# A change to a kernel

A Trainium2 kernel in raw Bass. Each change is traced through the code before it is run; then its result is given, and at the end why.

## The inputs

From the reference program:

~~~python
D_MODEL = 1024
BATCH = 1
SEQ = 1024
DEPTH = 1
D_MIX = D_MODEL
GROUP_WIDTH = D_MIX // 4
BLOCK_Q = 128
SB_HEADS = 4
SB_HEAD_DIM = GROUP_WIDTH // SB_HEADS
DA_HEADS = 4
DA_V_DIM = GROUP_WIDTH // DA_HEADS
DA_QK_DIM = DA_V_DIM // 2
DA_SUBLN_EPS = 1e-5
CONV_WIDTH = 3
RW_HEADS = 4
RW_HEAD_DIM = GROUP_WIDTH // RW_HEADS
RW_DECAY_RANK = 32
RW_A_RANK = 32
RW_GATE_RANK = 64
RW_LN_EPS = 64e-5
REL_BUCKETS = 32
REL_MAX_DIST = 128
N_EXPERTS = 16
N_EXPERT_GROUPS = 4
EXPERTS_PER_GROUP = N_EXPERTS // N_EXPERT_GROUPS
TOP_K = 2
D_EXPERT = 256
LN_EPS = 1e-5
DEEPNORM_ALPHA = (2 * DEPTH) ** 0.25
DEEPNORM_BETA = (8 * DEPTH) ** -0.25
SB_COLS = 3 * GROUP_WIDTH
DA_COLS = 3 * GROUP_WIDTH
SC_COLS = 3 * GROUP_WIDTH
RW_COLS = 3 * GROUP_WIDTH + RW_DECAY_RANK + RW_A_RANK + RW_GATE_RANK
P_IN = SB_COLS + DA_COLS + SC_COLS + RW_COLS
IN_SPLITS = [SB_COLS, SB_COLS + DA_COLS, SB_COLS + DA_COLS + SC_COLS]
kernel_name = 'hybrid_parallel_groups_grouped_moe'
~~~

The reference program's inputs, by name, type and shape:

~~~text
x: float32 [1, 1024, 1024]
w_in: float32 [1, 1024, 3200]
w_out: float32 [1, 1024, 1024]
da_lambda: float32 [1, 4, 32]
da_subln: float32 [1, 64]
sc_conv: float32 [1, 3, 256]
rw_mu: float32 [1, 896]
rw_vecs: float32 [1, 7, 256]
rw_w_up: float32 [1, 32, 256]
rw_a_up: float32 [1, 32, 256]
rw_g_up: float32 [1, 64, 256]
ln_gain: float32 [1, 2, 1024]
ln_bias: float32 [1, 2, 1024]
rel_bias: float32 [32, 4]
router_w: float32 [1024, 16]
router_b: float32 [16]
moe_w_in: float32 [1, 16, 1024, 512]
moe_w_down: float32 [1, 16, 256, 1024]
~~~

## The kernel

This version passes the check below. Parts that the changes do not touch are left out, as marked.

~~~python
import math
from contextlib import ExitStack
import numpy as np
import concourse.bass as bass
from concourse import mybir
F32 = mybir.dt.float32
I32 = mybir.dt.int32
ALU = mybir.AluOpType
ACT = mybir.ActivationFunctionType
AX = mybir.AxisListType
D, T, P = 1024, 1024, 128
KD = D // P
NT = T // P
GW = 256
HD = 64
RW_COLS = 3 * GW + 128
P_IN = 9 * GW + RW_COLS
NE, FE = 16, 256
EPG = 4
ALPHA = 2 ** 0.25
LAM_INIT = 0.8 - 0.6
DECAY = math.exp(-0.5)
NEG = -1e30
BLOCKS = NE + (2 * T - NE) // P
NBP = 32
SB0, DA0, SC0, RW0 = 0, 3 * GW, 6 * GW, 9 * GW
BUCKETS, MAX_DIST = 32, 128
LT5 = 3 * P
RW_SHARE = 1.0
IDENT, SU, UI, SL, ONES, BO, BM, M1, M1T, MB, NEGD, SCANM, NCST = 0, 1, 2, 3, 4, 5, 6, 7, 8, 9, 15, 16, 17
def constants():
    r = np.arange(P)
    row, col = r[:, None], r[None, :]
    c = np.zeros((P, NCST, P), np.float32)
    c[:, IDENT] = row == col
    c[:, SU] = row < col
    c[:, UI] = row <= col
    c[:, SL] = row > col
    c[:, ONES] = 1
    c[:, BO] = row // HD == col // HD
    c[:, BM] = (row // HD == col // HD) / HD
    def level(b):
        return (row // (2 * b) == col // (2 * b)) & (row // b % 2 == 1) & (col // b % 2 == 0)
    c[:, M1] = level(1)
    c[:, M1T] = level(1).T
    for n in range(6):
        c[:, MB + n] = level(2 << n)
    c[:, NEGD] = np.where(row > col, 0.0, NEG)
    c[:, SCANM] = np.broadcast_to(col != 0, (P, P))
    d = 2 * P - 1 - np.arange(LT5)
    n = np.maximum(d, 0)
    nf = np.maximum(n, 1).astype(np.float32)
    big = 16 + (np.log(nf / np.float32(16)) / np.float32(math.log(MAX_DIST / 16)) * np.float32(16)).astype(np.int32)
    bucket = np.where(n < 16, n, np.minimum(big, BUCKETS - 1))
    hot = np.zeros((BUCKETS + 1, LT5), np.float32)
    hot[bucket[d >= 0], np.nonzero(d >= 0)[0]] = 1
    hot[BUCKETS, d < 0] = NEG
    s = np.zeros((P, 64), np.float32)
    s[:, 0:NBP] = np.arange(NBP)
    s[0:32, 32] = -2.0
    s[32:, 32] = -1.0
    s[:, 33], s[:, 34], s[:, 35] = 64e-5, 1e-5, 1.0
    tok = (np.arange(NT)[None, :] * P + r[:, None]).astype(np.int32)
    return {"c_mats": c.reshape(P, NCST * P), "c_hot": hot, "c_small": s, "c_tok": tok}
def layer_kernel(nc, x, w_in, w_out, da_lambda, da_subln, sc_conv, rw_mu, rw_vecs, rw_w_up, rw_a_up, rw_g_up,
# ... lines 66 to 68 left out
    with ctx:
        ctx.enter_context(nc.allow_non_contiguous_dma("small parameter columns"))
        def sb(name, shape, dt=F32):
            return ctx.enter_context(nc.sbuf_tensor(name, shape, dt))
        def sem(name):
            return ctx.enter_context(nc.semaphore(name))
        bias_d = nc.dram_tensor("bias_d", [4, P * LT5], F32)
        x1_d = nc.dram_tensor("x1_d", [T, D], F32)
        y_d = nc.dram_tensor("y_d", [BLOCKS * P, D], F32)
        slot_d = nc.dram_tensor("slot_d", [NBP * P, 1], I32)
        cst = sb("cst", [P, NCST, P])
        small = sb("small", [P, 64])
# ... lines 81 to 93 left out
        stat = sb("stat", [P, 64])
        mixT = sb("mixT", [P, 8, T])
        qk = sb("qk", [P, 8, T])
        vt = sb("vt", [P, NT, 2 * GW])
# ... lines 98 to 101 left out
        def region(at, *dims):
            n = 1
            for d in dims:
                n *= d
            v = arena[:, at:at + n]
            if len(dims) == 2:
                return v.rearrange("p (a b) -> p a b", a=dims[0])
            if len(dims) == 3:
                return v.rearrange("p (a b c) -> p a b c", a=dims[0], b=dims[1])
            return v
        def C(i):
            return cst[:, i, :]
        pz = [ctx.enter_context(nc.psum_tensor(f"pz{i}", [P, 1024], F32)) for i in range(2)]
        pb = [ctx.enter_context(nc.psum_tensor(f"pb{i}", [P, 512], F32)) for i in range(4)]
        bank = [pz[0][:, 0:512], pz[0][:, 512:1024], pz[1][:, 0:512], pz[1][:, 512:1024]] + [b[:, :] for b in pb]
        names = """kk_scale ln_done rw_rstd da_rstd var_ready row_rstd mats_in consts zeroed x_turned xT_ready fill_done fill_evac mix_diff mixed low_exp low_ready aux_done aux_evac
            aux_devac conv_u conv_done sq_ready decay_ready decays bonus_ready rwe_done
            bias_up bias_rows bias_evac bias_st bias_far
            x_init rw_init mean_done centred squared var_done rw_out
            sb_z sb_soft sb_log sb_w da_z da_max da_prob da_attn at_t at_wT at_o at_evac
            da_sq da_ms da_done lam_prod lam_exp rw_fill rw_evac rw_copied rw_vevac
            wout_in op_done op_sum x1_ready x1_st x1_t x1_tev rl_done rl_ev route_exp route_sel cnt_done
            slot_zero slot_sc slot_in gather up_done exp_g gated h_t h_tev down_done y_ev xg_t xg_tev
            fin_ready out_st gb_in ids_ready vchain achain pchain""".split()
        S = {n: sem(n) for n in names}
        x_in = [sem(f"x_in{i}") for i in range(2)]
        w_arr = [sem(f"w_arr{i}") for i in range(4)]
        wv_in = sem("wv_in")
        t5_in = sem("t5_in")
        xr_in = [sem(f"xr_in{i}") for i in range(2)]
        wd_in = [sem(f"wd_in{i}") for i in range(2)]
        we_in = [sem(f"we_in{i}") for i in range(2)]
        xg_in = [sem(f"xg_in{i}") for i in range(2)]
        y_st = [sem(f"y_st{i}") for i in range(2)]
        yg_in = [sem(f"yg_in{i}") for i in range(2)]
        block = ctx.enter_context(nc.Block())
        xT = region(0, KD, T)
        wring = region(8192, 4, KD, P)
        xs = region(12288, 2, T)
        wv = region(12288, KD, 512)
        tiles = []
# ... lines 143 to 150 left out
        NTILE, V_AT = len(tiles), 13
        NFILL = 2 * NTILE + NT
        rw_order = [6, 2, 3, 0, 1, 4, 5]
        def fill_of(t):
            return 2 * t + (NT if t >= V_AT else 0)
# ... lines 156 to 167 left out
        NCONST = 17
# ... lines 169 to 174 left out
        KEYS = ["LT", "L", "RbT", "AkT", "RkT", "AkV"]
# ... lines 176 to 186 left out
        NRW = len(rw_fills)
# ... lines 188 to 191 left out
        def da_logits(it, m):
            i = items[it][1]
            c0 = 512 * (it % 2) if i < 4 else 0
            return pz[m][:, c0:c0 + (i + 1) * P]
        items = [("sb", i, hh) for i in range(NT) for hh in range(4)] + [("da", i, hh) for i in range(NT) for hh in range(4)]
        NI, NSB = len(items), len(items) // 2
        turn_at, halves = [], 0
        for _, i, _ in items:
            turn_at.append(halves)
            halves += 1 + i // 4
        def evacuator(g):
            return "act" if rw_fills[g][2] in ("Ta", "Tb", "Tk", "Tv", "AkV", "U", "Y") else "dve"
        evacs = {e: [sum(evacuator(f) == e for f in range(g + 1)) for g in range(NRW)] for e in ("act", "dve")}
        def rw_operands(g):
            m, h, key = rw_fills[g]
            lev = int(key[-1]) if key[-1].isdigit() else 0
            need = {"AkV": "AkT", "U": "XT5", "RP": "U", "NG": "U", "S0": "NG", "S1": "S0", "Y": "S0"}.get(key)
            if key[0] == "W":
                need = f"X{lev - 1}" if lev else "LT"
            elif key[0] == "X":
                need = f"W{lev}"
            return max(g - 2, at[m, h, need] if need else 0)
        def parts(it):
            return 1 + items[it][1] // 4
        def make_plan():
            lanes = {}
            HOP = 0.15
            def add(eng, step, cost, *deps):
                lanes.setdefault((eng, step[0]), []).append((step, cost, [d for d in deps if d]))
            def vec(n):
                return 0.06 + n / 960
            def sca(n):
                return 0.2 + n / 1200
# ... lines 225 to 298 left out
        x1 = region(0, NT, T)
        gb = qk[:, 0:4, :]
# ... lines 301 to 308 left out
        xg = [mixT[:, i, :] for i in range(2)]
        xgT = [mixT[:, 2 + i, :].rearrange("p (k t) -> p k t", k=KD) for i in range(2)]
        yb = [mixT[:, 4 + i, :] for i in range(2)]
        hb = [mixT[:, 6, i * 512:i * 512 + 256] for i in range(2)]
        eb = [mixT[:, 6, i * 512 + 256:i * 512 + 512] for i in range(2)]
        hTb = [mixT[:, 7, i * 256:(i + 1) * 256].rearrange("p (k t) -> p k t", k=2) for i in range(2)]
        slots = sb("slots", [P, 2, NT], I32)
        gates = sb("gates", [P, 2, NT])
        ids = sb("ids", [P, NBP], I32)
        slot_tok = sb("slot_tok", [P, NBP], I32)
        @block.sync
        def _(sp):
            const = S["consts"]
            sp.dma_start(cst[:, :, :], c_mats.rearrange("p (i c) -> p i c", c=P)).then_inc(S["mats_in"], 16)
            def load_w(t):
                if t >= 4:
                    sp.wait_ge(S["fill_done"], fill_of(t - 4) + 2)
                c0 = tiles[t][0]
                sp.dma_start(wring[:, t % 4], w_in[0, :, c0:c0 + P].rearrange("(k p) c -> p k c", p=P)).then_inc(w_arr[t % 4], 16)
            for i in range(NT):
# ... lines 329 to 331 left out
                if i < 4:
                    load_w(i)
            sp.dma_start(small[:, :], c_small).then_inc(const, 16)
            sp.dma_start(tok[:, :], c_tok).then_inc(const, 16)
            sp.dma_start(mu[:, :], rw_mu.rearrange("o (j p) -> p (o j)", p=P)).then_inc(const, 16)
# ... lines 337 to 349 left out
                sp.dma_start(subg[HD * h:HD * h + HD, :], da_subln.rearrange("o p -> p o")).then_inc(const, 16)
            sp.wait_ge(S["x_turned"], 16)
            sp.dma_start(wv[:, :, 0:GW], w_in[0, :, SB0 + 2 * GW:SB0 + 3 * GW].rearrange("(k p) c -> p k c", p=P)).then_inc(wv_in, 16)
            sp.dma_start(wv[:, :, GW:], w_in[0, :, DA0 + 2 * GW:DA0 + 3 * GW].rearrange("(k p) c -> p k c", p=P)).then_inc(wv_in, 16)
            for t in range(4, NTILE):
                if t == 6:
                    sp.wait_ge(S["bias_evac"], 4)
                    sp.dma_start(bias_d[:, :].rearrange("h (p m) -> p h m", p=P), brows).then_inc(S["bias_st"], 16)
                load_w(t)
            sp.wait_ge(S["bias_st"], 16)
            sp.wait_ge(S["fill_done"], 2 * V_AT + NT)
            for h in range(4):
                src = bass.AP(bias_d, h * P * LT5 + P - 1, [[LT5 - 1, P], [1, 2 * P]])
                sp.dma_start(t5[:, h, :], src).then_inc(t5_in, 16)
            sp.wait_ge(S["sb_z"], NSB)
            for n, g in enumerate((ln_gain, ln_bias)):
                for l in range(2):
                    sp.dma_start(gb[:, 2 * l + n, :], g[0, l, :].partition_broadcast(P)).then_inc(S["gb_in"], 16)
            sp.wait_ge(S["rw_out"], 1)
            sp.dma_start(wout, w_out[0].rearrange("(k p) n -> p k n", p=P)).then_inc(S["wout_in"], 16)
            sp.wait_ge(S["da_z"], 2 * (NI - NSB))
            for i in range(NT):
                if i >= 2:
                    sp.wait_ge(S["op_sum"], i - 1)
                sp.dma_start(xr[:, i % 2], x[0, i * P:(i + 1) * P, :]).then_inc(xr_in[i % 2], 16)
                if i >= 1:
                    sp.wait_ge(S["x1_ready"], i)
                    sp.dma_start(x1_d[(i - 1) * P:i * P, :], x1[:, i - 1, :]).then_inc(S["x1_st"], 16)
            sp.wait_ge(S["x1_ready"], NT)
            sp.dma_start(x1_d[(NT - 1) * P:, :], x1[:, NT - 1, :]).then_inc(S["x1_st"], 16)
            sp.wait_ge(S["ids_ready"], 1)
            for b in range(BLOCKS):
                e = sp.value_load(ids[0:1, b:b + 1], min_val=0, max_val=NE - 1)
                if b >= 2:
                    sp.wait_ge(S["up_done"], b - 1)
                sp.dma_start(weu[b % 2], moe_w_in[0, bass.ds(e, 1), :, :].rearrange("o (k p) n -> p (o k) n", p=P)).then_inc(we_in[b % 2], 16)
                if b >= 2:
                    sp.wait_ge(S["down_done"], b - 1)
                sp.dma_start(wed[b % 2], moe_w_down[0, bass.ds(e, 1), :, :].rearrange("o (k p) n -> p (o k) n", p=P)).then_inc(wd_in[b % 2], 16)
                if b >= 2:
                    sp.wait_ge(S["y_ev"], 2 * (b - 1))
                    sp.dma_start(y_d[(b - 2) * P:(b - 1) * P, :], yb[b % 2]).then_inc(y_st[b % 2], 16)
            for b in (BLOCKS - 2, BLOCKS - 1):
                sp.wait_ge(S["y_ev"], 2 * (b + 1))
                sp.dma_start(y_d[b * P:(b + 1) * P, :], yb[b % 2]).then_inc(y_st[b % 2], 16)
            for i in range(NT):
                sp.wait_ge(S["fin_ready"], i + 1)
                sp.dma_start(out[0, i * P:(i + 1) * P, :], x1[:, i, :]).then_inc(S["out_st"], 16)
            sp.wait_ge(S["out_st"], 16 * NT)
        @block.gpsimd
        def _(pool):
            pool.memset(rw[:, :, 0:1], 0.0)
            pool.memset(ids[:, :], 0).then_inc(S["zeroed"], 1)
            pool.wait_ge(S["zeroed"], 1)
            pool.dma_start(slot_d[:, :].rearrange("(b p) o -> p (b o)", p=P), ids[:, :]).then_inc(S["slot_zero"], 16)
            for m, s in enumerate(rw_order):
                pool.wait_ge(S["fill_evac"], 2 * (m + 1))
                if m >= 4:
                    pool.wait_ge(S["mixed"], m - 3)
                pool.tensor_tensor(mixT[:, m % 4, :], rw[:, s, 0:T], rw[:, s, 1:T + 1], ALU.subtract).then_inc(S["mix_diff"], 1)
            pool.wait_ge(S["fill_evac"], 26)
            for j in range(2):
                pool.tensor_tensor(sc[:, 2 + j, :], sc[:, 2 + j, :], sc[:, 4 + j, :], ALU.mult).then_inc(S["conv_u"], 1)
            for m in range(NT // 2):
                for h in range(2):
                    pool.wait_ge(S["rw_evac"], evacs["dve"][at[m, h, "L"]])
                    idb = C(IDENT).unsqueeze(1).to_broadcast([P, 4, P])
                    cb = cbs[h]
                    pool.tensor_tensor(cb["X"], cb["X"], idb, ALU.add)
                    pool.tensor_tensor(cb["XT"], cb["LT"], C(M1T).unsqueeze(1).to_broadcast([P, 4, P]), ALU.mult).then_inc(S["pchain"], 1)
                    pool.wait_ge(S["pchain"], 2 * m + h + 1)
                    pool.tensor_tensor(cb["XT"], cb["XT"], idb, ALU.add).then_inc(S["rw_init"], 1)
            pool.wait_ge(S["ids_ready"], 1)
            pool.wait_ge(S["slot_zero"], 16)
            for i in range(NT):
                for s in range(2):
                    pool.indirect_dma_start(slot_d[:, :], bass.IndirectOffsetOnAxis(ap=slots[:, s, i:i + 1], axis=0),
                                            tok[:, i:i + 1], None).then_inc(S["slot_sc"], 16)
            pool.wait_ge(S["slot_sc"], 16 * 2 * NT)
            pool.dma_start(slot_tok[:, :], slot_d[:, :].rearrange("(b p) o -> p (b o)", p=P)).then_inc(S["slot_in"], 16)
            pool.wait_ge(S["slot_in"], 16)
            pool.wait_ge(S["x1_st"], 16 * NT)
            for b in range(BLOCKS):
                if b >= 2:
                    pool.wait_ge(S["xg_t"], b - 1)
                pool.indirect_dma_start(xg[b % 2], None, x1_d[:, :],
                                        bass.IndirectOffsetOnAxis(ap=slot_tok[:, b:b + 1], axis=0)).then_inc(xg_in[b % 2], 16)
            nst = [(BLOCKS + 1) // 2, BLOCKS // 2]
            for i in range(2):
                pool.wait_ge(y_st[i], 16 * nst[i])
            for i in range(NT):
                if i >= 2:
                    pool.wait_ge(S["fin_ready"], i - 1)
                for s in range(2):
                    pool.indirect_dma_start(mixT[:, 2 * (i % 2) + s, :], None, y_d[:, :],
                                            bass.IndirectOffsetOnAxis(ap=slots[:, s, i:i + 1], axis=0)).then_inc(yg_in[i % 2], 16)
        @block.scalar
        def _(act):
            nc.scalar.preload_act_table_set("natural_log_exp_and_others")
            A = nc.scalar.activation
            act.wait_ge(S["consts"], 16 * NCONST)
            act.wait_ge(S["lam_prod"], 1)
            A(lam[:, 2:4], lam[:, 0:2], ACT.Exp).then_inc(S["lam_exp"], 1)
            def evac(n):
                kind, t, half = fills[n]
                act.wait_ge(S["fill_done"], n + 1)
                src = bank[4 + n % 4]
                if kind == "v":
                    A(vt[:, t, :], src, ACT.Copy).then_inc(S["fill_evac"], 1)
                else:
                    if t == V_AT and half == 0:
                        act.wait_ge(S["bias_st"], 16)
                    if n == NFILL - 8:
                        act.wait_ge(S["rwe_done"], 1)
                    A(tiles[t][1][:, half * 512:(half + 1) * 512], src, ACT.Copy, scale=tiles[t][2]).then_inc(S["fill_evac"], 1)
            for n in range(NFILL):
                evac(n)
                if n == 15:
                    act.wait_ge(S["mixed"], 1)
                    A(rw[0:32, 6, 1:T + 1], rw[0:32, 6, 1:T + 1], ACT.Exp, scale=-2.0)
                    A(rw[64:128, 6, 1:T + 1], rw[64:128, 6, 1:T + 1], ACT.Exp, scale=-1.0).then_inc(S["low_exp"], 1)
                if n == 18:
                    act.wait_ge(S["mixed"], 7)
                    for a in range(12):
# ... lines 474 to 476 left out
                        if what < 2:
                            A(dst, bank[a % 4], ACT.Exp, bias=stat[:, 2 * what + j:2 * what + j + 1], scale=-1.0).then_inc(S["aux_evac"], 1)
                        else:
                            A(dst, bank[a % 4], ACT.Copy).then_inc(S["aux_evac"], 1)
                if n == 29:
                    act.wait_ge(S["aux_devac"], 4)
                    A(S2, S2, ACT.Ln).then_inc(S["ln_done"], 1)
                    act.wait_ge(S["ln_done"], 1)
                    A(S2, S2, ACT.Exp, scale=-0.5).then_inc(S["kk_scale"], 1)
                if n == 28:
                    act.wait_ge(S["decay_ready"], 1)
# ... lines 488 to 493 left out
            def soft(it):
                n, p = (items[it][1] + 1) * P, it % 2
                act.wait_ge(S["sb_z"], it + 1)
                if it >= 2:
                    act.wait_ge(S["sb_log"], it - 1)
                A(bufE[p][:, 0:n], pz[p][:, 0:n], ACT.Abs).then_inc(S["achain"], 1)
                links[0] += 2
                act.wait_ge(S["achain"], links[0] - 1)
                A(bufE[p][:, 0:n], bufE[p][:, 0:n], ACT.Exp, scale=-1.0).then_inc(S["achain"], 1)
                act.wait_ge(S["achain"], links[0])
                A(bufE[p][:, 0:n], bufE[p][:, 0:n], ACT.Ln, bias=1.0).then_inc(S["sb_soft"], 1)
            def probs(it, m):
                _, i, _ = items[it]
                n, p = (i + 1) * P, it % 2
                act.wait_ge(S["da_max"], 2 * (it - NSB) + m + 1)
                act.wait_ge(S["at_t"], turn_at[it - 1])
                A((bufS, bufE)[m][p][:, 0:n], da_logits(it, m), ACT.Exp, bias=stat[:, 16 + 4 * p + m:17 + 4 * p + m],
                  accum_out=stat[:, 18 + 4 * p + m:19 + 4 * p + m]).then_inc(S["da_prob"], 1)
            def turned_act(it, part):
                i, p = items[it][1], it % 2
                act.wait_ge(S["at_t"], turn_at[it] + part + 1)
                if it >= 2:
                    act.wait_ge(S["at_o"], it - 1)
                k0, k1 = 4 * part, min(i + 1, 4 * part + 4)
                A(bufT[p][:, k0:k1, :], bank[4][:, 0:(k1 - k0) * P].rearrange("p (k t) -> p k t", t=P), ACT.Copy).then_inc(S["at_wT"], 1)
# ... lines 519 to 534 left out
            def rw_norm_act():
                for q in range(4):
                    j, half = q // 2, q % 2
                    act.wait_ge(S["centred"], q + 1)
                    A(S1[:, j, half * 512:(half + 1) * 512], rV[:, j, half * 512:(half + 1) * 512], ACT.Square).then_inc(S["squared"], 1)
                for q in range(4):
                    j, half = q // 2, q % 2
                    act.wait_ge(S["var_done"], q + 1)
                    a = A(S2[:, j, half * 512:(half + 1) * 512], bank[6 + q % 2], ACT.Ln, bias=small[:, 33:34])
                    a.then_inc(S["rw_vevac"], 1)
                act.wait_ge(S["rw_vevac"], 4)
                A(S2, S2, ACT.Exp, scale=-0.5).then_inc(S["rw_rstd"], 1)
# ... lines 547 to 569 left out
            act.wait_ge(S["ln_done"], 2)
            A(PT2, PT2, ACT.Exp, scale=-0.5).then_inc(S["da_rstd"], 1)
            def row_scale(n):
                act.wait_ge(S["var_ready"], n + 1)
                A(stat[:, 14:15], stat[:, 13:14], ACT.Ln, bias=small[:, 34:35]).then_inc(S["ln_done"], 1)
                act.wait_ge(S["ln_done"], n + 3)
                A(stat[:, 14:15], stat[:, 14:15], ACT.Exp, scale=-0.5).then_inc(S["row_rstd"], 1)
            row_scale(0)
            for i in range(NT):
# ... lines 579 to 586 left out
                act.wait_ge(S["rl_done"], i + 1)
                A(rl[:, i, :], bank[6][:, 0:NE], ACT.Exp, scale=-1.0).then_inc(S["rl_ev"], 1)
            def xg_copy(b):
                act.wait_ge(S["xg_t"], b + 1)
                if b >= 2:
                    act.wait_ge(S["up_done"], b - 1)
                for c in range(2):
                    a = A(xgT[b % 2][:, 4 * c:4 * c + 4, :], bank[c].rearrange("p (k t) -> p k t", t=P), ACT.Copy)
                a.then_inc(S["xg_tev"], 1)
            def gate_exp(b):
                act.wait_ge(S["up_done"], b + 1)
                A(eb[b % 2], bank[4 + b % 2][:, 0:FE], ACT.Exp, scale=-1.0).then_inc(S["exp_g"], 1)
            act.wait_ge(S["ids_ready"], 1)
            xg_copy(0)
            for b in range(BLOCKS):
                gate_exp(b)
                if b + 1 < BLOCKS:
                    xg_copy(b + 1)
                act.wait_ge(S["h_t"], b + 1)
                A(hTb[b % 2], bank[6][:, 0:FE].rearrange("p (k t) -> p k t", t=P), ACT.Copy).then_inc(S["h_tev"], 1)
                act.wait_ge(S["down_done"], b + 1)
                if b >= 2:
                    act.wait_ge(y_st[b % 2], 16 * (b // 2))
                A(yb[b % 2][:, 0:512], bank[2], ACT.Copy).then_inc(S["y_ev"], 1)
            for i in range(NT):
                row_scale(NT + i)
        @block.vector
        def _(v):
            V = nc.vector
            chain = [0]
            def link(ins):
                chain[0] += 1
                ins.then_inc(S["vchain"], 1)
                v.wait_ge(S["vchain"], chain[0])
            TT, TS, STT = V.tensor_tensor, V.tensor_scalar, V.scalar_tensor_tensor
            def sigmoid(a):
                link(TS(a, a, 1.0, None, ALU.add))
                return V.reciprocal(a, a)
# ... lines 625 to 629 left out
            link(V.memset(bias_l, 1.0))
            V.tensor_copy(bias_l[0:BUCKETS], relb[:, :].unsqueeze(2).to_broadcast([BUCKETS, 4, P])).then_inc(S["bias_up"], 1)
            link(TT(lp[:, 0:3:2, :], lp[:, 0:3:2, :], lp[:, 1:4:2, :], ALU.mult))
            V.tensor_reduce(lam[:, 0:2], lp[:, 0:3:2, :], AX.X, ALU.add).then_inc(S["lam_prod"], 1)
# ... lines 634 to 710 left out
            def bc(i):
                return C(i).unsqueeze(1).to_broadcast([P, 4, P])
# ... lines 713 to 779 left out
            def logits(it, m):
                _, i, hh = items[it]
                n, p = (i + 1) * P, it % 2
                near = min(n, 2 * P)
                z = da_logits(it, m)
                if it == NSB and m == 0:
                    v.wait_ge(t5_in, 64)
                v.wait_ge(S["da_z"], 2 * (it - NSB) + m + 1)
                link(TT(z[:, n - near:n], z[:, n - near:n], t5[:, hh, 2 * P - near:2 * P], ALU.add))
                V.tensor_reduce(stat[:, 16 + 4 * p + m:17 + 4 * p + m], z, AX.X, ALU.max, negate=True).then_inc(S["da_max"], 1)
            def combine(it, step):
                _, i, hh = items[it]
                n, p = (i + 1) * P, it % 2
                r = stat[:, 40 + 4 * p:44 + 4 * p]
                if step == "c1":
                    v.wait_ge(S["da_prob"], 2 * (it - NSB) + 2)
                    link(V.reciprocal(r[:, 0:2], stat[:, 18 + 4 * p:20 + 4 * p]))
                    link(TT(r[:, 2:3], r[:, 1:2], lam[:, 4:5], ALU.mult))
                    link(TS(bufS[p][:, 0:n], bufS[p][:, 0:n], r[:, 0:1], None, ALU.mult))
                else:
                    STT(bufS[p][:, 0:n], bufE[p][:, 0:n], r[:, 2:3], bufS[p][:, 0:n], ALU.mult, ALU.add).then_inc(S["da_attn"], 1)
# ... lines 801 to 824 left out
            def norm(s, dst, l):
                norms[0] += 1
                bn = stat[:, 0:12].rearrange("p (c k) -> p c k", k=6)
                for c in range(2):
                    last = V.bn_stats(bn[:, c, :], s[:, c * 512:(c + 1) * 512])
                link(last)
                V.bn_aggr(stat[:, 12:14], bn).then_inc(S["var_ready"], 1)
                v.wait_ge(S["row_rstd"], norms[0])
                link(TS(s, s, stat[:, 12:13], stat[:, 14:15], ALU.subtract, ALU.mult))
                link(TT(s, s, gb[:, 2 * l, :], ALU.mult))
                return TT(dst, s, gb[:, 2 * l + 1, :], ALU.add)
# ... lines 836 to 845 left out
            def r3(n):
                return rt[:, n * 128:(n + 1) * 128].rearrange("p (i e) -> p i e", i=NT)
# ... lines 848 to 863 left out
            def ranks(val, rank, n):
                for j in range(EPG):
                    last = V.memset(rank[:, :, j], float(EPG - 1 - j))
                link(last)
                for a in range(EPG):
                    for b in range(a + 1, EPG):
                        link(TT(cmp_[:, 0:n], val[:, :, a], val[:, :, b], ALU.is_ge))
                        TT(rank[:, :, b], rank[:, :, b], cmp_[:, 0:n], ALU.add)
                        link(TT(rank[:, :, a], rank[:, :, a], cmp_[:, 0:n], ALU.subtract))
# ... lines 873 to 911 left out
            eh = mixT[:, 7, 0:NBP * NE].rearrange("p (b e) -> p b e", b=NBP)
            v.wait_ge(S["op_done"], NT)
            link(TT(eh, small[:, 0:NBP].unsqueeze(2).to_broadcast([P, NBP, NE]), ends.unsqueeze(1).to_broadcast([P, NBP, NE]), ALU.is_ge))
            ef = rt2[:, 416:448]
            link(V.tensor_reduce(ef, eh, AX.X, ALU.add))
            link(TS(ef, ef, float(NE - 1), None, ALU.min))
            v.wait_ge(S["slot_zero"], 16)
            V.tensor_copy(ids[:, :], ef).then_inc(S["ids_ready"], 1)
            def gated(b):
                v.wait_ge(S["exp_g"], b + 1)
                g, e, h = bank[4 + b % 2], eb[b % 2], hb[b % 2]
                if b >= 2:
                    v.wait_ge(S["h_t"], b - 1)
                link(sigmoid(e))
                link(TT(e, e, g[:, 0:FE], ALU.mult))
                TT(h, e, g[:, FE:2 * FE], ALU.mult).then_inc(S["gated"], 1)
            gated(0)
            for b in range(BLOCKS):
                if b + 1 < BLOCKS:
                    gated(b + 1)
                v.wait_ge(S["down_done"], b + 1)
                if b >= 2:
                    v.wait_ge(y_st[b % 2], 16 * (b // 2))
                V.tensor_copy(yb[b % 2][:, 512:1024], bank[3]).then_inc(S["y_ev"], 1)
            for i in range(NT):
                v.wait_ge(yg_in[i % 2], 32 * (i // 2 + 1))
                ya, yb2 = mixT[:, 2 * (i % 2), :], mixT[:, 2 * (i % 2) + 1, :]
                s = x1[:, i, :]
                link(TS(s, s, ALPHA, None, ALU.mult))
                link(TS(ya, ya, gates[:, 0, i:i + 1], None, ALU.mult))
                link(STT(ya, yb2, gates[:, 1, i:i + 1], ya, ALU.mult, ALU.add))
                link(TT(s, s, ya, ALU.add))
                norm(s, s, 1).then_inc(S["fin_ready"], 1)
        @block.tensor
        def _(pe):
            MM = nc.tensor.matmul
            def turn(o, i):
                return nc.tensor.transpose(o, i, C(IDENT))
            pe.wait_ge(S["mats_in"], 16)
# ... lines 951 to 1075 left out
            def sb_scores(it):
                _, i, hh = items[it]
                h, j, n, p = hh % 2, hh // 2, (i + 1) * P, it % 2
                if it >= 2:
                    pe.wait_ge(S["sb_log"], it - 1)
                lo = HD * h
                for c in range(0, n, 512):
                    e = min(n, c + 512)
                    last = MM(pz[p][:, c:e], qk[lo:lo + HD, j, i * P:(i + 1) * P], qk[lo:lo + HD, 2 + j, c:e], start=True, stop=True)
                last.then_inc(S["sb_z"], 1)
# ... lines 1086 to 1111 left out
            def values(it, part):
                kind, i, hh = items[it]
                h, p = hh % 2, it % 2
                lo, v0 = HD * h, (GW if kind == "da" else 0) + hh * HD
                pe.wait_ge(S["at_wT"], turn_at[it] + part + 1)
                if part == 0 and it >= 4:
                    pe.wait_ge(S["at_evac"], it - 3)
                for k in range(4 * part, min(i + 1, 4 * part + 4)):
                    last = MM(bank[5][lo:lo + HD, (it % 4) * P:(it % 4 + 1) * P], vt[:, k, v0:v0 + HD], bufT[p][:, k, :], start=k == 0, stop=k == i)
                if part == i // 4:
                    last.then_inc(S["at_o"], 1)
# ... lines 1123 to 1131 left out
            def project(i):
                if i >= 2:
                    pe.wait_ge(S["op_sum"], i - 1)
                for c in range(2):
                    for k in range(8):
                        last = MM(pz[i % 2][:, c * 512:(c + 1) * 512], mixT[:, k, i * P:(i + 1) * P], wout[:, k, c * 512:(c + 1) * 512], start=k == 0, stop=k == 7)
                last.then_inc(S["op_done"], 1)
# ... lines 1139 to 1161 left out
            def gather_turn(b):
                pe.wait_ge(xg_in[b % 2], 16 * (b // 2 + 1))
                if b >= 1:
                    pe.wait_ge(S["xg_tev"], b)
                for k in range(KD):
                    last = turn(bank[k // 4][:, (k % 4) * P:(k % 4 + 1) * P], xg[b % 2][:, k * P:(k + 1) * P])
                last.then_inc(S["xg_t"], 1)
            def up(b):
                pe.wait_ge(S["xg_tev"], b + 1)
                pe.wait_ge(we_in[b % 2], 16 * (b // 2 + 1))
                if b >= 2:
                    pe.wait_ge(S["gated"], b - 1)
                for k in range(KD):
                    last = MM(bank[4 + b % 2], xgT[b % 2][:, k, :], weu[b % 2][:, k, :], start=k == 0, stop=k == KD - 1)
                last.then_inc(S["up_done"], 1)
            def down(b):
                pe.wait_ge(S["gated"], b + 1)
                if b >= 1:
                    pe.wait_ge(S["h_tev"], b)
                for k in range(2):
                    last = turn(bank[6][:, k * P:(k + 1) * P], hb[b % 2][:, k * P:(k + 1) * P])
                last.then_inc(S["h_t"], 1)
                pe.wait_ge(S["h_tev"], b + 1)
                pe.wait_ge(wd_in[b % 2], 16 * (b // 2 + 1))
                if b >= 1:
                    pe.wait_ge(S["y_ev"], 2 * b)
                for c in range(2):
                    for k in range(2):
                        last = MM(bank[2 + c], hTb[b % 2][:, k, :], wed[b % 2][:, k, c * 512:(c + 1) * 512], start=k == 0, stop=k == 1)
                last.then_inc(S["down_done"], 1)
            pe.wait_ge(S["ids_ready"], 1)
            gather_turn(0)
            up(0)
            for b in range(BLOCKS):
                if b + 1 < BLOCKS:
                    gather_turn(b + 1)
                    up(b + 1)
                down(b)
_INS = ['x', 'w_in', 'w_out', 'da_lambda', 'da_subln', 'sc_conv', 'rw_mu', 'rw_vecs', 'rw_w_up', 'rw_a_up', 'rw_g_up',
        'ln_gain', 'ln_bias', 'rel_bias', 'router_w', 'router_b', 'moe_w_in', 'moe_w_down']
def kernel(**inputs):
    import concourse.bacc as _bacc
    from concourse.bass_utils import run_bass_kernel_spmd as _run
    nc = _bacc.Bacc("TRN2", target_bir_lowering=False, num_devices=1)
    arrays, args = {}, []
    values = {n: np.ascontiguousarray(inputs[n]) for n in _INS}
    values.update(constants())
    for name, a in values.items():
        arrays[f"in_{name}"] = a
        args.append(nc.dram_tensor(f"in_{name}", a.shape, mybir.dt.from_np(a.dtype), kind="ExternalInput").ap())
    args.append(nc.dram_tensor("out_0", (1, T, D), F32, kind="ExternalOutput").ap())
    layer_kernel(nc, *args)
    r = _run(nc, [arrays], core_ids=[0])
    return r.results[0]["out_0"]
~~~

## The check

Each version is built for the chip and then run in the instruction-level simulator with its race detector on. The run must end, and the outputs must be finite and agree with the reference within bounds. A version can fail by a data race, a semaphore race, a deadlock, NaN or inf, wrong values, a read of memory that it has not written, or a refusal by the build. The simulator fills memory that was never written with NaN and refuses most reads of bytes that still belong to an earlier tile. The race detector takes semaphore waits and drains, with what follows from them, as order. Queue order serves between TensorE's matmuls and transposes, except in the row-tile case below; on another engine it does not order a compute instruction's write after an earlier compute instruction's read, whatever the distance. It also counts as data races, when nothing orders them, two engines on one PSUM bank and 32-partition quadrant, reads included; two matmuls from different row tiles of one tiling mode into one bank and quadrant; and two Pool instructions in which different Q7 cores both read or both write the same 16 partitions, the cores being counted from each operand's start partition. A wait on an engine's compute instruction covers its earlier compute instructions. Most reads of SBUF or PSUM bytes last written under another tensor's name are refused, padding included.

## Change 1, to the kernel above

~~~diff
--- before.py
+++ after.py
@@ -1,5 +1,5 @@
 import math
-from contextlib import ExitStack
+from contextlib import ExitStack, nullcontext
 import numpy as np
 import concourse.bass as bass
 from concourse import mybir
@@ -26,7 +26,7 @@
 SB0, DA0, SC0, RW0 = 0, 3 * GW, 6 * GW, 9 * GW
 BUCKETS, MAX_DIST = 32, 128
 LT5 = 3 * P
-RW_SHARE = 1.0
+RW_SHARE = 0.9
 IDENT, SU, UI, SL, ONES, BO, BM, M1, M1T, MB, NEGD, SCANM, NCST = 0, 1, 2, 3, 4, 5, 6, 7, 8, 9, 15, 16, 17
 def constants():
     r = np.arange(P)
@@ -122,7 +122,7 @@
             da_sq da_ms da_done lam_prod lam_exp rw_fill rw_evac rw_copied rw_vevac
             wout_in op_done op_sum x1_ready x1_st x1_t x1_tev rl_done rl_ev route_exp route_sel cnt_done
             slot_zero slot_sc slot_in gather up_done exp_g gated h_t h_tev down_done y_ev xg_t xg_tev
-            fin_ready out_st gb_in ids_ready vchain achain pchain""".split()
+            y_zero y_scaled fin_stat fin_norm fin_gain fin_ready out_st gb_in ids_ready vchain achain pchain""".split()
         S = {n: sem(n) for n in names}
         x_in = [sem(f"x_in{i}") for i in range(2)]
         w_arr = [sem(f"w_arr{i}") for i in range(4)]
@@ -133,7 +133,7 @@
         we_in = [sem(f"we_in{i}") for i in range(2)]
         xg_in = [sem(f"xg_in{i}") for i in range(2)]
         y_st = [sem(f"y_st{i}") for i in range(2)]
-        yg_in = [sem(f"yg_in{i}") for i in range(2)]
+        yg_in = [sem(f"yg_in{i}") for i in range(4)]
         block = ctx.enter_context(nc.Block())
         xT = region(0, KD, T)
         wring = region(8192, 4, KD, P)
@@ -316,6 +316,14 @@
         gates = sb("gates", [P, 2, NT])
         ids = sb("ids", [P, NBP], I32)
         slot_tok = sb("slot_tok", [P, NBP], I32)
+        def used_blocks(eng):
+            return eng.value_load(ids[0:1, NBP - 1:NBP], min_val=NE, max_val=BLOCKS)
+        def when_used(eng, used, b):
+            return eng.If(used > b) if b >= NE else nullcontext()
+        def sum_bufs(i):
+            return mixT[:, 2 * (i % 4), :], mixT[:, 2 * (i % 4) + 1, :]
+        def fin_stat(i):
+            return [stat[:, 48 + 4 * (i % 4) + k:49 + 4 * (i % 4) + k] for k in range(4)]
         @block.sync
         def _(sp):
             const = S["consts"]
@@ -353,10 +361,14 @@
             sp.dma_start(wv[:, :, GW:], w_in[0, :, DA0 + 2 * GW:DA0 + 3 * GW].rearrange("(k p) c -> p k c", p=P)).then_inc(wv_in, 16)
             for t in range(4, NTILE):
                 if t == 6:
+                    sp.wait_ge(S["zeroed"], 1)
+                    zeros = vt[:, 0:2, :].rearrange("p a n -> p (a n)").unsqueeze(1).to_broadcast([P, BLOCKS - NE, D])
+                    sp.dma_start(y_d[NE * P:, :].rearrange("(b p) n -> p b n", p=P), zeros).then_inc(S["y_zero"], 16)
                     sp.wait_ge(S["bias_evac"], 4)
                     sp.dma_start(bias_d[:, :].rearrange("h (p m) -> p h m", p=P), brows).then_inc(S["bias_st"], 16)
                 load_w(t)
             sp.wait_ge(S["bias_st"], 16)
+            sp.wait_ge(S["y_zero"], 16)
             sp.wait_ge(S["fill_done"], 2 * V_AT + NT)
             for h in range(4):
                 src = bass.AP(bias_d, h * P * LT5 + P - 1, [[LT5 - 1, P], [1, 2 * P]])
@@ -377,21 +389,33 @@
                     sp.dma_start(x1_d[(i - 1) * P:i * P, :], x1[:, i - 1, :]).then_inc(S["x1_st"], 16)
             sp.wait_ge(S["x1_ready"], NT)
             sp.dma_start(x1_d[(NT - 1) * P:, :], x1[:, NT - 1, :]).then_inc(S["x1_st"], 16)
-            sp.wait_ge(S["ids_ready"], 1)
-            for b in range(BLOCKS):
-                e = sp.value_load(ids[0:1, b:b + 1], min_val=0, max_val=NE - 1)
+            def load_up(b, e):
                 if b >= 2:
                     sp.wait_ge(S["up_done"], b - 1)
                 sp.dma_start(weu[b % 2], moe_w_in[0, bass.ds(e, 1), :, :].rearrange("o (k p) n -> p (o k) n", p=P)).then_inc(we_in[b % 2], 16)
+            def load_down(b, e):
                 if b >= 2:
                     sp.wait_ge(S["down_done"], b - 1)
                 sp.dma_start(wed[b % 2], moe_w_down[0, bass.ds(e, 1), :, :].rearrange("o (k p) n -> p (o k) n", p=P)).then_inc(wd_in[b % 2], 16)
-                if b >= 2:
-                    sp.wait_ge(S["y_ev"], 2 * (b - 1))
-                    sp.dma_start(y_d[(b - 2) * P:(b - 1) * P, :], yb[b % 2]).then_inc(y_st[b % 2], 16)
-            for b in (BLOCKS - 2, BLOCKS - 1):
+            def store_y(b):
                 sp.wait_ge(S["y_ev"], 2 * (b + 1))
                 sp.dma_start(y_d[b * P:(b + 1) * P, :], yb[b % 2]).then_inc(y_st[b % 2], 16)
+            sp.wait_ge(S["op_done"], NT)
+            load_up(0, 0)
+            load_down(0, 0)
+            sp.wait_ge(S["ids_ready"], 1)
+            used = used_blocks(sp)
+            for b in range(1, BLOCKS):
+                with when_used(sp, used, b):
+                    e = sp.value_load(ids[0:1, b:b + 1], min_val=0, max_val=NE - 1)
+                    load_up(b, e)
+                    load_down(b, e)
+                if b >= 2:
+                    with when_used(sp, used, b - 2):
+                        store_y(b - 2)
+            for b in (BLOCKS - 2, BLOCKS - 1):
+                with when_used(sp, used, b):
+                    store_y(b)
             for i in range(NT):
                 sp.wait_ge(S["fin_ready"], i + 1)
                 sp.dma_start(out[0, i * P:(i + 1) * P, :], x1[:, i, :]).then_inc(S["out_st"], 16)
@@ -399,6 +423,7 @@
         @block.gpsimd
         def _(pool):
             pool.memset(rw[:, :, 0:1], 0.0)
+            pool.memset(vt[:, 0:2, :], 0.0)
             pool.memset(ids[:, :], 0).then_inc(S["zeroed"], 1)
             pool.wait_ge(S["zeroed"], 1)
             pool.dma_start(slot_d[:, :].rearrange("(b p) o -> p (b o)", p=P), ids[:, :]).then_inc(S["slot_zero"], 16)
@@ -429,20 +454,29 @@
             pool.dma_start(slot_tok[:, :], slot_d[:, :].rearrange("(b p) o -> p (b o)", p=P)).then_inc(S["slot_in"], 16)
             pool.wait_ge(S["slot_in"], 16)
             pool.wait_ge(S["x1_st"], 16 * NT)
+            used = used_blocks(pool)
             for b in range(BLOCKS):
-                if b >= 2:
-                    pool.wait_ge(S["xg_t"], b - 1)
-                pool.indirect_dma_start(xg[b % 2], None, x1_d[:, :],
-                                        bass.IndirectOffsetOnAxis(ap=slot_tok[:, b:b + 1], axis=0)).then_inc(xg_in[b % 2], 16)
-            nst = [(BLOCKS + 1) // 2, BLOCKS // 2]
-            for i in range(2):
-                pool.wait_ge(y_st[i], 16 * nst[i])
+                with when_used(pool, used, b):
+                    if b >= 2:
+                        pool.wait_ge(S["xg_t"], b - 1)
+                    pool.indirect_dma_start(xg[b % 2], None, x1_d[:, :],
+                                            bass.IndirectOffsetOnAxis(ap=slot_tok[:, b:b + 1], axis=0)).then_inc(xg_in[b % 2], 16)
+            for b in range(NE - 2, BLOCKS):
+                with when_used(pool, used, b):
+                    pool.wait_ge(y_st[b % 2], 16 * (b // 2 + 1))
+            def token_rows(i):
+                if i >= 4:
+                    pool.wait_ge(S["fin_stat"], i - 3)
+                for s in range(2):
+                    pool.indirect_dma_start(sum_bufs(i)[s], None, y_d[:, :],
+                                            bass.IndirectOffsetOnAxis(ap=slots[:, s, i:i + 1], axis=0)).then_inc(yg_in[i % 4], 16)
+            for i in range(4):
+                token_rows(i)
             for i in range(NT):
-                if i >= 2:
-                    pool.wait_ge(S["fin_ready"], i - 1)
-                for s in range(2):
-                    pool.indirect_dma_start(mixT[:, 2 * (i % 2) + s, :], None, y_d[:, :],
-                                            bass.IndirectOffsetOnAxis(ap=slots[:, s, i:i + 1], axis=0)).then_inc(yg_in[i % 2], 16)
+                if i + 4 < NT:
+                    token_rows(i + 4)
+                pool.wait_ge(S["fin_gain"], i + 1)
+                pool.tensor_tensor(x1[:, i, :], x1[:, i, :], gb[:, 3, :], ALU.add).then_inc(S["fin_ready"], 1)
         @block.scalar
         def _(act):
             nc.scalar.preload_act_table_set("natural_log_exp_and_others")
@@ -455,6 +489,8 @@
                 act.wait_ge(S["fill_done"], n + 1)
                 src = bank[4 + n % 4]
                 if kind == "v":
+                    if t == 0:
+                        act.wait_ge(S["y_zero"], 16)
                     A(vt[:, t, :], src, ACT.Copy).then_inc(S["fill_evac"], 1)
                 else:
                     if t == V_AT and half == 0:
@@ -597,19 +633,41 @@
                 act.wait_ge(S["up_done"], b + 1)
                 A(eb[b % 2], bank[4 + b % 2][:, 0:FE], ACT.Exp, scale=-1.0).then_inc(S["exp_g"], 1)
             act.wait_ge(S["ids_ready"], 1)
+            used = used_blocks(act)
             xg_copy(0)
             for b in range(BLOCKS):
-                gate_exp(b)
+                with when_used(act, used, b):
+                    gate_exp(b)
                 if b + 1 < BLOCKS:
-                    xg_copy(b + 1)
-                act.wait_ge(S["h_t"], b + 1)
-                A(hTb[b % 2], bank[6][:, 0:FE].rearrange("p (k t) -> p k t", t=P), ACT.Copy).then_inc(S["h_tev"], 1)
-                act.wait_ge(S["down_done"], b + 1)
-                if b >= 2:
-                    act.wait_ge(y_st[b % 2], 16 * (b // 2))
-                A(yb[b % 2][:, 0:512], bank[2], ACT.Copy).then_inc(S["y_ev"], 1)
+                    with when_used(act, used, b + 1):
+                        xg_copy(b + 1)
+                with when_used(act, used, b):
+                    act.wait_ge(S["h_t"], b + 1)
+                    A(hTb[b % 2], bank[6][:, 0:FE].rearrange("p (k t) -> p k t", t=P), ACT.Copy).then_inc(S["h_tev"], 1)
+                    act.wait_ge(S["down_done"], b + 1)
+                    if b >= 2:
+                        act.wait_ge(y_st[b % 2], 16 * (b // 2))
+                    A(yb[b % 2][:, 0:512], bank[2], ACT.Copy).then_inc(S["y_ev"], 1)
+            def scale_rows(i):
+                act.wait_ge(yg_in[i % 4], 32 * (i // 4 + 1))
+                ya, _ = sum_bufs(i)
+                A(ya, ya, ACT.Copy, scale=gates[:, 0, i:i + 1]).then_inc(S["y_scaled"], 1)
+            def normalise(i):
+                mean, var, minus, rstd = fin_stat(i)
+                act.wait_ge(S["fin_stat"], i + 1)
+                A(rstd, var, ACT.Ln, bias=small[:, 34:35]).then_inc(S["achain"], 1)
+                act.wait_ge(S["achain"], links[0] + 1)
+                A(rstd, rstd, ACT.Exp, scale=-0.5).then_inc(S["achain"], 1)
+                act.wait_ge(S["achain"], links[0] + 2)
+                A(var, minus, ACT.Copy, scale=rstd).then_inc(S["achain"], 1)
+                links[0] += 3
+                act.wait_ge(S["achain"], links[0])
+                A(x1[:, i, :], x1[:, i, :], ACT.Identity, bias=var, scale=rstd).then_inc(S["fin_norm"], 1)
+            scale_rows(0)
             for i in range(NT):
-                row_scale(NT + i)
+                if i + 1 < NT:
+                    scale_rows(i + 1)
+                normalise(i)
         @block.vector
         def _(v):
             V = nc.vector
@@ -915,6 +973,7 @@
             ef = rt2[:, 416:448]
             link(V.tensor_reduce(ef, eh, AX.X, ALU.add))
             link(TS(ef, ef, float(NE - 1), None, ALU.min))
+            link(V.tensor_copy(ef[:, NBP - 1:NBP], ends[:, NE - 1:NE]))
             v.wait_ge(S["slot_zero"], 16)
             V.tensor_copy(ids[:, :], ef).then_inc(S["ids_ready"], 1)
             def gated(b):
@@ -925,23 +984,37 @@
                 link(sigmoid(e))
                 link(TT(e, e, g[:, 0:FE], ALU.mult))
                 TT(h, e, g[:, FE:2 * FE], ALU.mult).then_inc(S["gated"], 1)
+            v.wait_ge(S["ids_ready"], 1)
+            used = used_blocks(v)
             gated(0)
             for b in range(BLOCKS):
                 if b + 1 < BLOCKS:
-                    gated(b + 1)
-                v.wait_ge(S["down_done"], b + 1)
-                if b >= 2:
-                    v.wait_ge(y_st[b % 2], 16 * (b // 2))
-                V.tensor_copy(yb[b % 2][:, 512:1024], bank[3]).then_inc(S["y_ev"], 1)
+                    with when_used(v, used, b + 1):
+                        gated(b + 1)
+                with when_used(v, used, b):
+                    v.wait_ge(S["down_done"], b + 1)
+                    if b >= 2:
+                        v.wait_ge(y_st[b % 2], 16 * (b // 2))
+                    V.tensor_copy(yb[b % 2][:, 512:1024], bank[3]).then_inc(S["y_ev"], 1)
+            def gain(i):
+                v.wait_ge(S["fin_norm"], i + 1)
+                TT(x1[:, i, :], x1[:, i, :], gb[:, 2, :], ALU.mult).then_inc(S["fin_gain"], 1)
             for i in range(NT):
-                v.wait_ge(yg_in[i % 2], 32 * (i // 2 + 1))
-                ya, yb2 = mixT[:, 2 * (i % 2), :], mixT[:, 2 * (i % 2) + 1, :]
+                v.wait_ge(S["y_scaled"], i + 1)
+                ya, yb2 = sum_bufs(i)
                 s = x1[:, i, :]
-                link(TS(s, s, ALPHA, None, ALU.mult))
-                link(TS(ya, ya, gates[:, 0, i:i + 1], None, ALU.mult))
                 link(STT(ya, yb2, gates[:, 1, i:i + 1], ya, ALU.mult, ALU.add))
-                link(TT(s, s, ya, ALU.add))
-                norm(s, s, 1).then_inc(S["fin_ready"], 1)
+                link(STT(s, s, ALPHA, ya, ALU.mult, ALU.add))
+                bn = stat[:, 0:12].rearrange("p (c k) -> p c k", k=6)
+                for c in range(2):
+                    last = V.bn_stats(bn[:, c, :], s[:, c * 512:(c + 1) * 512])
+                link(last)
+                mean, _, minus, _ = fin_stat(i)
+                link(V.bn_aggr(stat[:, 48 + 4 * (i % 4):50 + 4 * (i % 4)], bn))
+                TS(minus, mean, -1.0, None, ALU.mult).then_inc(S["fin_stat"], 1)
+                if i >= 1:
+                    gain(i - 1)
+            gain(NT - 1)
         @block.tensor
         def _(pe):
             MM = nc.tensor.matmul
@@ -1190,13 +1263,16 @@
                         last = MM(bank[2 + c], hTb[b % 2][:, k, :], wed[b % 2][:, k, c * 512:(c + 1) * 512], start=k == 0, stop=k == 1)
                 last.then_inc(S["down_done"], 1)
             pe.wait_ge(S["ids_ready"], 1)
+            used = used_blocks(pe)
             gather_turn(0)
             up(0)
             for b in range(BLOCKS):
                 if b + 1 < BLOCKS:
-                    gather_turn(b + 1)
-                    up(b + 1)
-                down(b)
+                    with when_used(pe, used, b + 1):
+                        gather_turn(b + 1)
+                        up(b + 1)
+                with when_used(pe, used, b):
+                    down(b)
 _INS = ['x', 'w_in', 'w_out', 'da_lambda', 'da_subln', 'sc_conv', 'rw_mu', 'rw_vecs', 'rw_w_up', 'rw_a_up', 'rw_g_up',
         'ln_gain', 'ln_bias', 'rel_bias', 'router_w', 'router_b', 'moe_w_in', 'moe_w_down']
 def kernel(**inputs):
~~~

### Trace

1. The hunks, in order.
 - `nullcontext` is imported.
 - `RW_SHARE` goes from 1.0 to 0.9.
 - New semaphores: `y_zero y_scaled fin_stat fin_norm fin_gain`. `yg_in` goes from 2 to 4.
 - Helpers: `used_blocks` (reads `ids[0:1, 31:32]`), `when_used`, `sum_bufs` (all 8 `mixT` slots), `fin_stat` (`stat` columns 48 to 63).
 - SP: zero-fills `y_d` rows 2048 on from `vt`, loads block 0's weights early, guards later loads and stores with an If.
 - Pool: memsets `vt[:, 0:2]`, guards gathers, runs `token_rows`, adds `gb[:, 3]`.
 - ACT: waits `y_zero` before `vt`, guards blocks, runs `scale_rows` and `normalise`.
 - DVE: puts the total into `ef` column 31, guards blocks, uses a new final loop with `gain`.
 - PE: guards blocks.

2. `RW_SHARE`: its use is not in the printed lines (make_plan is partly left out), so its effect on the lanes cannot be traced.

3. Zero fill. `BLOCKS` = 16 + 2032//128 = 31, so `y_d` has 3968 rows and `y_d[NE * P:, :]` has 1920 = 15 x 128. The source is [128, 15, 1024], a broadcast of two 512-wide `vt` rows; a source may repeat. Pool writes `vt` before the `ids` memset that raises `zeroed`, and SP waits `zeroed` >= 1. ACT overwrites `vt` only after `act.wait_ge(S["y_zero"], 16)`. SP also waits `y_zero` before any `store_y`. Whether an omitted line uses `vt` for something earlier is not visible. In the printed lines this closes.

4. The used count. `ends[:, NE - 1:NE]` goes into `ef` column 31 after the min with 15, and is linked before the copy into `ids`. Blocks 0 to 30 use columns 0 to 30, so column 31 is free. If `ends` is a running sum of ceil(count/128), the total is at least 2048/128 = 16 and at most 31, so the declared bounds fit. ACT, PE, Pool and DVE each wait `ids_ready` before `value_load`, and SP does too.

5. SP order. Block 0's weights are loaded for expert 0 after `op_done` >= 8. Do `weu` and `wed` overlap anything the router still reads? Their definitions lie in lines 301 to 308, left out, so this stays open. The choice of expert 0 is right if that expert has a token. Stores: trip b=2 stores block 0, b=16 stores 14, b=30 stores 28, and the tail stores 29 and 30. With used = 24, blocks 24 on are skipped in loads and stores alike. The used blocks form a prefix, so counts such as `up_done` and `y_ev` agree across engines.

6. Pool's join. Blocks 14 and 15 are always used. For used = 24 the last waits are `y_st[0]` >= 16*12 for b=22 and `y_st[1]` >= 16*12 for b=23. SP issued those stores after `y_ev`, and the evacuations followed `down_done`. So `mixT` is free of `xg`, `xgT`, `hb`, `hTb` and `yb` before `token_rows(0)` to `token_rows(3)` write its 8 slots. Closed by `pool.wait_ge(y_st[b % 2], 16 * (b // 2 + 1))`.

7. Final loop, data order. Tile 0: ACT waits `yg_in[0]` >= 32, scales, raises `y_scaled`; DVE sums and raises `fin_stat`; ACT makes `rstd` and normalises; DVE multiplies the gain; Pool adds and raises `fin_ready`. Tile 4 reuses buffer 0 after `fin_stat` >= 1, when both DVE reads of that buffer are done. DVE rewrites columns 48 and 49 in tile 4 after `gain(2)` waited `fin_norm` >= 3, which covers tile 0. ACT rewriting `rstd` for tile 4 follows `achain` waits in tile 3 that cover tile 0's Identity. Is there a wait cycle among Pool, ACT and DVE? Gather 5 needs `fin_gain` 1, that needs `gain(0)` in DVE's trip 1, and that needs only gathers 0 and 1. No cycle.

8. Compile-time counters under a runtime If. ACT's `links[0]` is advanced in `normalise`, which stands outside every If, and the guarded ACT bodies do not touch `achain`. That one stays exact.

9. DVE's `chain[0]` is a different case. `link` does `chain[0] += 1`, `ins.then_inc(S["vchain"], 1)`, `v.wait_ge(S["vchain"], chain[0])`. The Python count advances when the code is built; the semaphore advances only when the instruction runs. `gated(b)` holds three links: one inside `sigmoid` (`link(TS(a, a, 1.0, None, ALU.add))`), `link(sigmoid(e))`, and `link(TT(e, e, g[:, 0:FE], ALU.mult))`. From b = 16 up, `gated` is built inside `with when_used(v, used, b + 1):`, which is a real `eng.If(used > b)`.

10. By hand with C = the count before `gated(0)`. Building all 31 blocks brings `chain[0]` to C + 93. Inside the loop the used prefix keeps its targets exact: block 16, if used, waits C + 49, C + 50 and C + 51, which are reached. At run time with used = 24 only 72 increments arrive, so `vchain` stops at C + 72. The next link is `link(STT(ya, yb2, gates[:, 1, i:i + 1], ya, ALU.mult, ALU.add))` with target C + 94. The STT raises `vchain` to C + 73 and DVE waits for C + 94. Does anything else raise `vchain`? In the printed lines only `link` does, on DVE's own stream, and there is no Else that adds the missing 21.

11. Can used be 31, so nothing is skipped? That needs padding of 31 x 128 - 2048 = 1920 rows, 120 per expert on average. Ordinary routing gives about 63 padding rows per expert, near 24 blocks. So blocks are skipped and the shortfall is 3 x (31 - used).

12. Consequence. DVE stops in tile 0 of the final loop, before `fin_stat`. ACT then waits in `normalise(0)` for `fin_stat` >= 1, Pool waits in `token_rows(4)` for the same count, and SP waits for `fin_ready` >= 1. No engine can advance.

13. Weighing. The stall is certain on every schedule once any block is skipped. The open points (the early weight load, the changed share, earlier uses of `vt`) rest on omitted lines and are only possible faults. The forecast is a hang in the final loop, through the `vchain` target counted at build time across skipped If bodies.

Verdict before the run: it deadlocks (chance of passing: 4 in 100).

### Result

The version deadlocked.

~~~text
DeadlockException: Deadlock detected!
simulate(): machine quiescent with 29 timeline(s) still parked — deadlock:
  core 0 I-10553: parked on SemWait { wait: SyncWait { sync_type: semaphore, id: 97, ant_name: Some("barrier_Pool_Activation_PE_DVE_SP_release"), wait_mode: sem_ge_imm, wait_value: Some(1), wait_reg: None }, receive_overhead_ns: 12 }
  core 0 I-1429: parked on SemWait { wait: SyncWait { sync_type: semaphore, id: 187, ant_name: Some("fin_stat"), wait_mode: sem_ge_imm, wait_value: Some(1), wait_reg: None }, receive_overhead_ns: 8 }
  core 0 I-3111: parked on SemWait { wait: SyncWait { sync_type: semaphore, id: 187, ant_name: Some("fin_stat"), wait_mode: sem_ge_imm, wait_value: Some(1), wait_reg: None }, receive_overhead_ns: 8 }
[cut]
~~~

## Trying a fix

Steps 9 to 12 found this fault: I-1429 and I-3111 both park on `fin_stat` >= 1, as predicted for ACT and Pool. Guarded `gated(b)` needs a separate count whose targets depend on b alone; then skipped blocks leave `vchain` exact, without compensating increments.

~~~diff
--- before.py
+++ after.py
@@ -123,5 +123,5 @@
             wout_in op_done op_sum x1_ready x1_st x1_t x1_tev rl_done rl_ev route_exp route_sel cnt_done
             slot_zero slot_sc slot_in gather up_done exp_g gated h_t h_tev down_done y_ev xg_t xg_tev
-            y_zero y_scaled fin_stat fin_norm fin_gain fin_ready out_st gb_in ids_ready vchain achain pchain""".split()
+            y_zero y_scaled fin_stat fin_norm fin_gain fin_ready out_st gb_in ids_ready vchain achain pchain gchain""".split()
         S = {n: sem(n) for n in names}
         x_in = [sem(f"x_in{i}") for i in range(2)]
@@ -982,6 +982,8 @@
                 if b >= 2:
                     v.wait_ge(S["h_t"], b - 1)
-                link(sigmoid(e))
-                link(TT(e, e, g[:, 0:FE], ALU.mult))
+                steps = [lambda: TS(e, e, 1.0, None, ALU.add), lambda: V.reciprocal(e, e), lambda: TT(e, e, g[:, 0:FE], ALU.mult)]
+                for n, step in enumerate(steps):
+                    step().then_inc(S["gchain"], 1)
+                    v.wait_ge(S["gchain"], 3 * b + n + 1)
                 TT(h, e, g[:, FE:2 * FE], ALU.mult).then_inc(S["gated"], 1)
             v.wait_ge(S["ids_ready"], 1)
~~~

Block b waits for `gchain` 3b + 1 to 3b + 3, and the used blocks are a prefix, so each target is reached. `vchain` is no longer raised inside an If, so the final loop's targets hold. The same three waits order the three writes of `e`. One semaphore more is needed. The remaining risk is a fault in the final loop, which never ran, or in the early weight load over left-out regions. Chance of passing: 80 in 100.

The patched version passed the check.

The pass confirms the cause: with `gated` off `vchain`, the final loop runs to its end. The patch cures the fault and gives up nothing of the change; no other printed link stands inside a runtime If. "The final loop, which never ran" is false: its first gathers, `scale_rows(0)` and the first STT had run before the stall. The early weight load passed only along with everything else, and the patched version was not run on a chip.

## Why change 1 failed

A wait target counted while the kernel is built holds only if, whenever the wait is reached, every increment that the count includes also comes at run time, from the counted instruction or from another that makes up for it. The rule follows from the code of `link`. Before the change no block stood under an If: all of them ran, so the Python count and the semaphore agreed. A chip would hang too: the Trainium skill's page on debugging hangs lists unsatisfiable semaphore waits as a cause.

The trace in hindsight. The forecast of a hang was right. Steps 9 and 10 decided it, and both hold. Step 11's figure of about 24 used blocks was an estimate; the deadlock shows only that the count was below 31. Step 4 rested on a guess about `ends`, and steps 2, 3 and 5 left `RW_SHARE`, earlier uses of `vt` and the early weight load open. The patched version keeps all three, so under this check they did no harm.

To carry over. When a change puts existing instructions under a runtime If, check every helper they call for a semaphore target counted in Python while building, and compare the increments of a skipped body with the next wait outside it.
